# Macaron layer: two SwiGLU blocks around a state-space and attention mixer

A Trainium2 kernel in Tile, and a series of changes to it. Each change is traced through the code, then its result is given.

The kernel keeps a 256-token activation `x` transposed in SBUF and runs a half-weighted SwiGLU block, a mixer with an S5 state-space branch and causal attention, a second SwiGLU block and a final norm. Weights arrive in units of eight 128×128 tiles through a staging pool; ScalarE and VectorE split each unit into a high and a low part in a five-deep ring, and `mm3` issues three matmuls per weight tile. The RMS norm is computed apart from the matmuls: `norm` turns the sums of squares in `acc` into per-token factors `inv_tm`, and `spread` broadcasts them into `inv`, which later multiplies the matmul outputs. PSUM is divided into `ps_m` and `ps_a` with three slots each and `ps_s` with two, while the S5 tables are built from a generator between the column tiles of the first SwiGLU block. Semaphores are generated from the recorded reads and writes, and a tile takes its slot at its first write.

## The inputs

The reference program's inputs, by name, type and shape:

~~~text
x: float32 [1, 256, 1024]
ffn1_norm: float32 [1, 1024]
ffn1_w_gate: float32 [1, 1024, 2816]
ffn1_w_up: float32 [1, 1024, 2816]
ffn1_w_down: float32 [1, 2816, 1024]
mix_norm: float32 [1, 1024]
w_in: float32 [1, 1024, 4096]
ssm_a_re: float32 [1, 32, 64]
ssm_a_im: float32 [1, 32, 64]
ssm_b_re: float32 [1, 32, 64, 16]
ssm_b_im: float32 [1, 32, 64, 16]
ssm_c_re: float32 [1, 32, 16, 64]
ssm_c_im: float32 [1, 32, 16, 64]
ssm_d: float32 [1, 512]
ssm_log_dt: float32 [1, 32]
glu_w: float32 [1, 512, 512]
glu_b: float32 [1, 512]
w_branch_ssm: float32 [1, 512, 1024]
w_branch_attn: float32 [1, 512, 1024]
w_out: float32 [1, 1024, 1024]
ffn2_norm: float32 [1, 1024]
ffn2_w_gate: float32 [1, 1024, 2816]
ffn2_w_up: float32 [1, 1024, 2816]
ffn2_w_down: float32 [1, 2816, 1024]
final_norm: float32 [1024]
~~~

## The kernel

This version passes the check below.

~~~python
import math
from contextlib import ExitStack
import numpy as np
import concourse.bass as bass
import concourse.tile as tile
from concourse import mybir
from concourse._compat import with_exitstack
F32 = mybir.dt.float32
F32R = mybir.dt.float32r
I32 = mybir.dt.int32
AF = mybir.ActivationFunctionType
ALU = mybir.AluOpType
AX = mybir.AxisListType
PSUM = bass.MemoryType.PSUM
T = 256
D = 1024
KD = D // 128
FF = 2816
KF = FF // 128
SW = 512
NH = 8
HD = 64
NGP = 16
NC = 64
UT = 8
RB = 5
FH1, FH2 = 2, 1
RMS_EPS = 1e-6
NEG = -1e30
MAGIC = 12582912.0
TWO_PI = 2.0 * math.pi
C1 = 6.28125
C2 = math.floor((TWO_PI - C1) * 2.0 ** 18) / 2.0 ** 18
C3 = TWO_PI - C1 - C2
PI_LO = 3.1415925
TURN = 6.283185
EXP_C = [1.9875691500e-4, 1.3981999507e-3, 8.3334519073e-3, 4.1665795894e-2, 1.6666665459e-1, 5.0000001201e-1, 1.0]
RSQRT_MAGIC = float(0x5F1FFFF9)
RSQRT_A = 0.703952253
RSQRT_B = 2.38924456
_COLS = {}
_off = 0
for _n, _w in (("ident", 128), ("mask", 128), ("cos", T), ("sin", T), ("chunk", NC), ("eye32", 32),
               ("glub", 4), ("d", 4), ("are", NGP), ("aim", NGP), ("ldt", NGP)):
    _COLS[_n] = (_off, _off + _w)
    _off += _w
CONST_W = _off
@with_exitstack
def hybrid_layer(ctx: ExitStack, tc: tile.TileContext, xT, wst, consts, bc, out):
    nc = tc.nc
    V, S, G, PE = nc.vector, nc.scalar, nc.gpsimd, nc.tensor
    NU = wst.shape[0]
    cp = ctx.enter_context(tc.tile_pool(name="cp", bufs=1))
    ring = ctx.enter_context(tc.tile_pool(name="ring", bufs=RB))
    stg = ctx.enter_context(tc.tile_pool(name="stg", bufs=4))
    ev = ctx.enter_context(tc.tile_pool(name="ev", bufs=2))
    ps_m = ctx.enter_context(tc.tile_pool(name="ps_m", bufs=3, space=PSUM))
    ps_s = ctx.enter_context(tc.tile_pool(name="ps_s", bufs=2, space=PSUM))
    ps_a = ctx.enter_context(tc.tile_pool(name="ps_a", bufs=3, space=PSUM))
    ctx.enter_context(tc.manual_schedule())
    def tt(out, a, b, op=ALU.mult, eng=None):
        (eng or V).tensor_tensor(out=out, in0=a, in1=b, op=op)
    def ts(out, a, s1, op0, s2=None, op1=None, eng=None):
        if op1 is None:
            (eng or V).tensor_scalar(out=out, in0=a, scalar1=s1, scalar2=None, op0=op0)
        else:
            (eng or V).tensor_scalar(out=out, in0=a, scalar1=s1, scalar2=s2, op0=op0, op1=op1)
    def stt(out, a, s, b, op0, op1):
        V.scalar_tensor_tensor(out=out, in0=a, scalar=s, in1=b, op0=op0, op1=op1)
    def act(out, a, func=AF.Copy, **kw):
        S.activation(out=out, in_=a, func=func, **kw)
    xg = cp.tile([128, 4 * KD + KD * T], F32, name="xg")
    gn = xg[:, 0:4 * KD].rearrange("p (a k) -> p a k", a=4)
    x = xg[:, 4 * KD:].rearrange("p (k t) -> p k t", k=KD)
    cst = cp.tile([128, CONST_W], F32, name="cst")
    def const(n):
        return cst[:, _COLS[n][0]:_COLS[n][1]]
    ident = const("ident")
    ones = cp.tile([128, 128], F32, name="ones")
    V.memset(ones, 1.0)
    warm = cp.tile([128, 1], F32, name="warm")
    act(warm, ones[:, 0:1], AF.Silu)
    halfpi = cp.tile([128, 1], F32, name="halfpi")
    V.memset(halfpi, math.pi / 2)
    inv = cp.tile([128, T], F32, name="inv")
    inv_tm = cp.tile([128, 2], F32, name="inv_tm")
    nrm = cp.tile([128, 2, 2], F32, name="nrm")
    acc = cp.tile([128, T], F32, name="acc")
    staged, split = {}, {}
    state = {"load": 0, "hi": 0, "lo": 0, "back": 0, "at": -1}
    LA = RB - 1
    def cuts(n):
        return [0, 256, 512, 1024] if n == 0 else [0, 512, 1024] if n == 1 else [0, 1024]
    def load(n, i):
        if i == 0:
            staged[n] = stg.tile([128, UT * 128], F32, name="stage", tag="stage")
        c = slice(*cuts(n)[i:i + 2])
        nc.sync.dma_start(out=staged[n][:, c], in_=wst[n, :, c])
    def hi(n, i):
        if i == 0:
            split[n] = [ring.tile([128, UT * 128], F32R, name="wh", tag="wh"), None]
            split.pop(n - RB, None)
        c = slice(*cuts(n)[i:i + 2])
        act(split[n][0][:, c], staged[n][:, c])
    def lo(n, i):
        if i == 0:
            split[n][1] = ring.tile([128, UT * 128], F32R, name="wl", tag="wl")
        c = slice(*cuts(n)[i:i + 2])
        tt(split[n][1][:, c], staged[n][:, c], split[n][0][:, c], ALU.subtract)
    def load_to(u):
        while state["load"] <= min(u, NU - 1):
            load(state["load"], 0)
            state["load"] += 1
    def split_hi(u):
        while state["hi"] <= min(u, NU - 1):
            load_to(state["hi"])
            hi(state["hi"], 0)
            state["hi"] += 1
    def split_lo(u):
        while state["lo"] <= min(u, NU - 1):
            split_hi(state["lo"])
            lo(state["lo"], 0)
            staged.pop(state["lo"])
            state["lo"] += 1
    deferred = []
    hooks = {}
    def weight(n, cnt=1):
        u, s = divmod(n, UT)
        if u > state["at"]:
            state["at"] = u
            split_hi(u + LA - state["back"])
            split_lo(u + LA - 1 - state["back"])
            load_to(u + LA + 2)
            while deferred:
                deferred.pop(0)()
            if u in hooks:
                hooks.pop(u)()
        h, lo = split[u]
        return h[:, s * 128:(s + cnt) * 128], lo[:, s * 128:(s + cnt) * 128]
    pos = [0]
    def mm3(ps, n, xh, xl, start, stop):
        wh, wl = weight(n)
        PE.matmul(ps, wh, xh, start=start, stop=False)
        PE.matmul(ps, wh, xl, start=False, stop=False)
        PE.matmul(ps, wl, xh, start=False, stop=stop)
    def gemm(xh, xl, nk, ps=None):
        if ps is None:
            ps = ps_m.tile([128, T], F32, name="mm", tag="mm")
        for k in range(nk):
            mm3(ps, pos[0] + k, xh[:, k, :], xl[:, k, :], k == 0, k == nk - 1)
        pos[0] += nk
        return ps
    xh = cp.tile([128, KD, T], F32R, name="xh")
    xl = cp.tile([128, KD, T], F32R, name="xl")
    def split_x(k, g):
        act(xh[:, k, :], x[:, k, :], scale=gn[:, g, k:k + 1])
        stt(xl[:, k, :], x[:, k, :], gn[:, g, k:k + 1], xh[:, k, :], ALU.mult, ALU.subtract)
    def square(k, first, last=False):
        dst = acc if first else ev.tile([128, T], F32, name="sq", tag="sq")
        act(dst, x[:, k, :], AF.Square)
        if not first:
            tt(acc, acc, dst, ALU.add, eng=V if last else G)
    def norm(extra=None):
        pss = [ps_a.tile([128, 1], F32, name="nps", tag="at") for _ in range(2)]
        terms = [acc] if extra is None else [acc, extra]
        for n, a in enumerate(terms):
            for i in range(2):
                for o in (0, 64):
                    PE.matmul(pss[i][o:o + 64, :], a[:, i * 128 + o:i * 128 + o + 64], ones[:, 0:1],
                              start=n == 0, stop=n == len(terms) - 1)
        v, t, y = nrm[:, 0, :], nrm[:, 1, :], inv_tm
        for i in range(2):
            ts(v[:, i:i + 1], pss[i], 1.0 / D, ALU.mult, RMS_EPS, ALU.add)
        ts(y.bitcast(I32), v.bitcast(I32), -0.5, ALU.mult, RSQRT_MAGIC, ALU.add)
        tt(t, y, y)
        tt(t, t, v)
        stt(y, t, RSQRT_B, y, ALU.subtract, ALU.mult)
        tt(t, y, y)
        stt(t, t, RSQRT_A * RSQRT_A, v, ALU.mult, ALU.mult)
        ts(v, t, -0.375 * RSQRT_A, ALU.mult, 1.25 * RSQRT_A, ALU.add)
        tt(v, v, t)
        stt(y, v, 1.875 * RSQRT_A, y, ALU.subtract, ALU.mult)
    def spread(copy=True):
        dg = ev.tile([128, 2, 128], F32, name="dg", tag="sq")
        ps = ps_a.tile([128, T], F32, name="ips", tag="at")
        for i in range(2):
            ts(dg[:, i, :], ident, inv_tm[:, i:i + 1], ALU.mult)
        PE.matmul(ps, ones, dg.rearrange("p a b -> p (a b)"), start=True, stop=True)
        act(inv, ps)
        return ps
    def psum(i):
        if i % 2:
            return ps_a.tile([128, T], F32, name="mma", tag="at")
        return ps_m.tile([128, T], F32, name="mm", tag="mm")
    def ffn(pool, bg, parts, norm_at, done):
        kh = KF // parts
        for f in range(parts):
            ah = pool.tile([128, kh, T], F32R, name="ah", tag="ah")
            al = pool.tile([128, kh, T], F32R, name="al", tag="al")
            def finish(j, gs, up):
                tt(gs, gs, up)
                act(ah[:, j, :], gs)
                deferred.append(lambda o=al[:, j, :], a=gs, b=ah[:, j, :]: tt(o, a, b, ALU.subtract))
            def gated(gp):
                gs = ev.tile([128, T], F32, name="gs", tag="gs")
                tt(gs, gp, inv)
                act(gs, gs, AF.Silu)
                return gs
            for j in range(kh):
                if f == 0 and j < 2:
                    if j == 0:
                        first = [psum(i) for i in range(4)]
                        for k in range(KD):
                            for i in range(4):
                                mm3(first[i], pos[0], xh[:, k, :], xl[:, k, :], k == 0, k == KD - 1)
                                pos[0] += 1
                            if k == norm_at:
                                norm()
                        if norm_at is None:
                            norm()
                        spread()
                    gs = gated(first[2 * j])
                    finish(j, gs, first[2 * j + 1])
                else:
                    gs = gated(gemm(xh, xl, KD, psum(0)))
                    finish(j, gs, gemm(xh, xl, KD, psum(1)))
                bg(1.5)
            for m in range(KD):
                ps = gemm(ah, al, kh)
                t = ev.tile([128, T], F32, name="dn", tag="sg")
                stt(t, ps, 0.5, inv, ALU.mult, ALU.mult)
                tt(x[:, m, :], t, x[:, m, :], ALU.add)
                if f == parts - 1:
                    done(m)
                bg(0.8)
    def s5_build(pool, tab):
        bct = pool.tile([128, 4, NGP, 32], F32, name="bct")
        def fetch():
            nc.sync.dma_start(out=cst, in_=consts)
            nc.sync.dma_start(out=bct, in_=bc.rearrange("p (a g n) -> p a g n", a=4, g=NGP))
        hooks[2] = fetch
        br, bi, cr, ci = (bct[:, i] for i in range(4))
        sm = pool.tile([128, 48, NGP], F32, name="sm")
        ki = pool.tile([128, NGP], I32, name="ki")
        names = {}
        def s(n):
            if n not in names:
                names[n] = len(names)
            return sm[:, names[n], :]
        def pts(out, a, s1, op0, s2=None, op1=None):
            ts(out, a, s1, op0, s2, op1, eng=G)
        def ptt(out, a, b, op=ALU.mult):
            tt(out, a, b, op, eng=G)
        def pstt(out, a, s1, b, op0, op1):
            pts(s("tmp"), a, s1, op0)
            ptt(out, s("tmp"), b, op1)
        def exp(dst, src):
            a, b, r, p = s("ea"), s("eb"), s("er"), s("ep")
            pts(a, src, 88.0, ALU.min, -87.0, ALU.max)
            pts(b, a, 1.0 / math.log(2.0), ALU.mult, MAGIC, ALU.add)
            pts(b, b, MAGIC, ALU.subtract)
            pstt(r, b, -0.693359375, a, ALU.mult, ALU.add)
            pstt(r, b, 2.12194440e-4, r, ALU.mult, ALU.add)
            pts(p, r, EXP_C[0], ALU.mult)
            for c in EXP_C[1:]:
                pstt(p, p, c, r, ALU.add, ALU.mult)
            pts(p, p, 1.0, ALU.add)
            pts(ki, b, 127.0, ALU.add, 8388608.0, ALU.mult)
            ptt(dst, p, ki.bitcast(F32))
        def reduce(dst, src, t):
            pts(t, src, 1.0 / TWO_PI, ALU.mult, MAGIC, ALU.add)
            pts(t, t, MAGIC, ALU.subtract)
            pstt(dst, t, -C1, src, ALU.mult, ALU.add)
            pstt(dst, t, -C2, dst, ALU.mult, ALU.add)
            pstt(dst, t, -C3, dst, ALU.mult, ALU.add)
        yield 0.0
        are, aim = const("are"), const("aim")
        dt, y, t = s("dt"), s("y"), s("t")
        exp(dt, const("ldt"))
        ptt(t, aim, dt)
        reduce(y, t, s("k"))
        phi = s("phi")
        pts(t, y, 4.0, ALU.mult)
        reduce(phi, t, s("k"))
        pts(y, y, PI_LO, ALU.min, -PI_LO, ALU.max)
        u, uh, ul = s("u"), s("uh"), s("ul")
        pts(u, phi, 1.0 / TWO_PI, ALU.mult)
        pts(uh, u, 48.0, ALU.add)
        pts(uh, uh, 48.0, ALU.subtract)
        ptt(ul, u, uh, ALU.subtract)
        yk = s("yk")
        ptt(t, are, dt)
        mag = s("mag")
        exp(mag, t)
        den = s("den")
        ptt(den, are, are)
        ptt(t, aim, aim)
        ptt(den, den, t, ALU.add)
        sn, cs = s("sn"), s("cs")
        yield 8.0
        act(yk, y, AF.Abs)
        act(sn, y, AF.Sin)
        act(cs, yk, AF.Sin, scale=-1.0, bias=halfpi)
        m2, m4 = s("m2"), s("m4")
        ptt(m2, mag, mag)
        ptt(m4, m2, m2)
        pr, pi = {}, {}
        for d in range(1, 5):
            pr[d], pi[d] = s(f"pr{d}"), s(f"pi{d}")
        ptt(pr[1], mag, cs)
        ptt(pi[1], mag, sn)
        def cmul(o, a, b):
            ptt(s("q1"), pr[a], pr[b])
            ptt(s("q2"), pi[a], pi[b])
            ptt(s("q3"), pr[a], pi[b])
            ptt(s("q4"), pi[a], pr[b])
            ptt(pr[o], s("q1"), s("q2"), ALU.subtract)
            ptt(pi[o], s("q3"), s("q4"), ALU.add)
        nr, fr, fi = s("nr"), s("fr"), s("fi")
        V.reciprocal(out=den, in_=den)
        pts(nr, pr[1], -1.0, ALU.add)
        ptt(s("q1"), nr, are)
        ptt(s("q2"), pi[1], aim)
        ptt(s("q3"), pi[1], are)
        ptt(s("q4"), nr, aim)
        ptt(s("q1"), s("q1"), s("q2"), ALU.add)
        ptt(s("q3"), s("q3"), s("q4"), ALU.subtract)
        ptt(fr, s("q1"), den)
        ptt(fi, s("q3"), den)
        cmul(2, 1, 1)
        cmul(3, 2, 1)
        cmul(4, 2, 2)
        npr, npi = {}, {}
        for d in range(1, 5):
            npr[d], npi[d] = s(f"npr{d}"), s(f"npi{d}")
            pts(npr[d], pr[d], -1.0, ALU.mult)
            pts(npi[d], pi[d], -1.0, ALU.mult)
        shape = [128, NGP, NC]
        t1 = pool.tile(shape, F32, name="t1", tag="t1")
        t2 = pool.tile(shape, F32, name="t2", tag="t2")
        ch = const("chunk")[:, None, :].to_broadcast(shape)
        C = tab.tile(shape, F32, name="rotc", tag="rotc")
        Sn = tab.tile(shape, F32, name="rots", tag="rots")
        tt(C, uh[:, :, None].to_broadcast(shape), ch)
        yield 1.2
        tt(Sn, ul[:, :, None].to_broadcast(shape), ch)
        yield 1.2
        tt(t1, C, Sn, ALU.add)
        yield 1.2
        ts(t1, t1, MAGIC, ALU.add, MAGIC, ALU.subtract)
        yield 0.7
        tt(t1, C, t1, ALU.subtract)
        yield 1.2
        tt(t1, t1, Sn, ALU.add)
        yield 1.2
        act(t2, t1, AF.Abs)
        act(Sn, t1, AF.Sin, scale=TURN)
        act(C, t2, AF.Sin, scale=-TURN, bias=halfpi)
        M4 = tab.tile(shape, F32, name="m4t", tag="m4t")
        G.tensor_copy(M4, m4[:, :, None].to_broadcast(shape))
        G.memset(M4[:, :, 0:1], 0.0)
        yield 0.1
        w = [128, NGP, 32]
        q1 = pool.tile(w, F32, name="q1", tag="t1")
        q2 = pool.tile(w, F32, name="q2", tag="t2")
        def bcast(a):
            return a[:, :, None].to_broadcast(w)
        def cpair(dst, ar, ai, br_, bi_, op):
            n = ar.shape[1]
            a1, a2 = q1[:, :n], q2[:, :n]
            tt(a1, ar, br_)
            tt(a2, ai, bi_)
            tt(dst, a1, a2, op)
        bbr = pool.tile(w, F32, name="bbr")
        bbi = pool.tile(w, F32, name="bbi")
        cpair(bbr, br, bi, bcast(fr), bcast(fi), ALU.subtract)
        yield 1.9
        cpair(bbi, bi, br, bcast(fr), bcast(fi), ALU.add)
        yield 1.9
        Rt = [tab.tile([128, NGP, 128], F32, name=f"rt{i}", tag=f"rt{i}") for i in range(2)]
        Rp = pool.tile([128, 8, 4, 32], F32, name="rp")
        CA = [tab.tile([128, NGP, 5, 32], F32, name=f"ca{i}") for i in range(2)]
        Tt = tab.tile([128, NGP, 4, 32], F32, name="tt")
        G.memset(Tt, 0.0)
        def fill_r(part, half):
            sl = slice(8 * half, 8 * half + 8)
            w8 = [128, 8, 32]
            def b8(a):
                return a[:, sl, None].to_broadcast(w8)
            for e in range(4):
                o = Rp[:, :, 3 - e, :]
                if e == 0:
                    act(o, (bbr, bbi)[part][:, sl])
                elif part == 0:
                    cpair(o, bbr[:, sl], bbi[:, sl], b8(pr[e]), b8(pi[e]), ALU.subtract)
                else:
                    cpair(o, bbr[:, sl], bbi[:, sl], b8(pi[e]), b8(pr[e]), ALU.add)
                yield 1.0 if e else 0.1
        def turn_r(part, half):
            for b in range(2):
                ps = ps_s.tile([128, 4, 128], F32, name="rps", tag="s5")
                for i in range(4):
                    PE.transpose(ps[:, i, :], Rp[:, 4 * b + i].rearrange("p a b -> p (a b)"), ident)
                g0 = 8 * half + 4 * b
                act(Rt[part][:, g0:g0 + 4, :], ps)
                yield 0.3
        g1 = pool.tile(w, F32, name="g1")
        g2 = pool.tile(w, F32, name="g2")
        def fill_c(part):
            for e in range(5):
                o = CA[part][:, :, e, :]
                if e == 0:
                    ts(o, (cr, ci)[part], 1.0 if part == 0 else -1.0, ALU.mult, eng=G)
                    continue
                ptt(g1, cr, bcast((pr, npi)[part][e]))
                ptt(g2, ci, bcast((pi, npr)[part][e]))
                ptt(o, g1, g2, (ALU.subtract, ALU.add)[part])
        fill_c(0)
        fill_c(1)
        for part in range(2):
            for half in range(2):
                yield from fill_r(part, half)
                yield 2.0
                yield from turn_r(part, half)
        kps = ps_s.tile([128, 4, 128], F32, name="kps", tag="s5")
        for j in range(4):
            for part in range(2):
                for q in range(4):
                    PE.matmul(kps[32 * q:32 * q + 32, j, :], (bbr, bbi)[part][:, 4 * j + q, :],
                              CA[part][:, 4 * j + q, 0:4, :].rearrange("p a b -> p (a b)"),
                              start=part == 0, stop=part == 1)
        yield 1.9
        ed = pool.tile([128, 4, 32], F32, name="ed")
        tt(ed, const("eye32")[:, None, :].to_broadcast([128, 4, 32]),
           const("d")[:, :, None].to_broadcast([128, 4, 32]))
        tt(kps[:, :, 0:32], kps[:, :, 0:32], ed, ALU.add)
        yield 1.9
        Tv = Tt.rearrange("p (j q) t n -> p j q (t n)", q=4)
        for q in range(4):
            for sh in range(4):
                act(Tv[32 * sh:32 * sh + 32, :, q, 32 * sh:128], kps[32 * q:32 * q + 32, :, 0:128 - 32 * sh])
            yield 0.5
        tab_out.update(C=C, S=Sn, M4=M4, Rt=Rt, CA=CA, T=Tt)
    tab_out = {}
    def mixer(pool, tab):
        C, Sn, M4, Rt, CA, Tt = (tab_out[n] for n in ("C", "S", "M4", "Rt", "CA", "T"))
        def token_major(name, side):
            acc2 = [ps_m.tile([128, 512], F32, name=name, tag="mm") for _ in range(2)]
            for k in range(KD):
                wh, wl = weight(pos[0], 4)
                for i in range(2):
                    sl = slice(i * 128, (i + 1) * 128)
                    PE.matmul(acc2[i], xh[:, k, sl], wh, start=k == 0, stop=False)
                    PE.matmul(acc2[i], xh[:, k, sl], wl, start=False, stop=False)
                    PE.matmul(acc2[i], xl[:, k, sl], wh, start=False, stop=k == KD - 1)
                pos[0] += 4
                if k in side:
                    side[k]()
            return acc2
        up = token_major("up", {2: norm})
        spread()
        cosi, sini = const("cos"), const("sin")
        U = pool.tile([128, NGP, 2, 32], F32, name="U")
        for i in range(2):
            us = pool.tile([128, 512], F32, name="us5", tag="us5", bufs=2)
            act(us, up[i], scale=inv_tm[:, i:i + 1])
            V.transpose(out=U[:, :, i, :], in_=us.rearrange("p (g n) -> p g n", g=NGP))
        Uc = U.rearrange("p g i c -> p g (i c)")
        tt(cosi, cosi, inv)
        tt(sini, sini, inv)
        Wr = pool.tile([128, NGP, NC], F32, name="Wr", tag="Wr")
        Wi = pool.tile([128, NGP, NC], F32, name="Wi", tag="Wi")
        W2r, W2i = Wr, Wi
        X = tab.tile([128, 2, NGP, NC], F32, name="X", tag="rt0")
        Xr, Xi = X[:, 0], X[:, 1]
        G.memset(Xr[:, :, 0:1], 0.0)
        G.memset(Xi[:, :, 0:1], 0.0)
        def enter_state(h):
            sl = slice(8 * h, 8 * h + 8)
            bp = [ps_s.tile([128, 8, NC], F32, name="bps", tag="s5") for _ in range(2)]
            for g2 in range(2):
                o = slice(64 * g2, 64 * g2 + 64)
                for gp in range(8):
                    for part in range(2):
                        PE.matmul(bp[part][o, gp, :], Rt[part][:, 8 * h + gp, o], Uc[:, 8 * h + gp, :],
                                  start=True, stop=True)
            t1 = pool.tile([128, 8, NC], F32, name="z1", tag="z1", bufs=2)
            t2 = pool.tile([128, 8, NC], F32, name="z2", tag="z2", bufs=2)
            tt(t1, bp[0], C[:, sl])
            tt(t2, bp[1], Sn[:, sl])
            tt(Wr[:, sl], t1, t2, ALU.add)
            t1 = pool.tile([128, 8, NC], F32, name="z1", tag="z1", bufs=2)
            t2 = pool.tile([128, 8, NC], F32, name="z2", tag="z2", bufs=2)
            tt(t1, bp[1], C[:, sl])
            tt(t2, bp[0], Sn[:, sl])
            tt(Wi[:, sl], t1, t2, ALU.subtract)
        def flat(a):
            return a.rearrange("p g c -> p (g c)")
        def scan(h):
            sl = slice(8 * h, 8 * h + 8)
            for a, b in ((Wr, W2r), (Wi, W2i)):
                V.tensor_tensor_scan(out=flat(b[:, sl]), data0=flat(M4[:, sl]), data1=flat(a[:, sl]), initial=0.0,
                                     op0=ALU.mult, op1=ALU.add)
        def leave_state(h):
            sl = slice(8 * h, 8 * h + 8)
            n = NC - 1
            for dst, a, b, op, eng in ((Xr, W2r, W2i, ALU.subtract, V), (Xi, W2i, W2r, ALU.add, G)):
                t1 = pool.tile([128, 8, NC], F32, name="z1", tag="z1", bufs=2)
                t2 = pool.tile([128, 8, NC], F32, name="z2", tag="z2", bufs=2)
                tt(t1[:, :, 0:n], a[:, sl, 0:n], C[:, sl, 0:n], eng=eng)
                tt(t2[:, :, 0:n], b[:, sl, 0:n], Sn[:, sl, 0:n], eng=eng)
                tt(dst[:, sl, 1:NC], t1[:, :, 0:n], t2[:, :, 0:n], op, eng=eng)
        yt = {}
        def s5_out(j):
            yp = ps_s.tile([128, 4, 4, 32], F32, name="yps", tag="s5")
            ypf = yp.rearrange("p g t n -> p g (t n)")
            for gg in range(4):
                for term in range(3):
                    for par in range(2):
                        gp = 2 * (4 * j + gg) + par
                        if term == 0:
                            l, r = Xr[:, gp, :], CA[0][:, gp, 1:5, :]
                        elif term == 1:
                            l, r = Xi[:, gp, :], CA[1][:, gp, 1:5, :]
                        else:
                            l, r = Uc[:, gp, :], Tt[:, gp]
                        PE.matmul(ypf[64 * par:64 * par + 64, gg, :], l, r.rearrange("p a b -> p (a b)"),
                                  start=term == 0, stop=term == 2)
            yg = pool.tile([128, 4, 4, 32], F32, name="yg", tag="us5", bufs=2)
            act(yg.rearrange("p t g n -> p g t n"), yp, AF.Gelu_apprx_tanh)
            return yg
        def s5_turn(j, yg):
            if j == 0:
                yhl = tab.tile([128, 2, 4, T], F32R, name="yhl", tag="rt1")
                yt["h"], yt["l"] = yhl[:, 0], yhl[:, 1]
                yt["f"] = pool.tile([128, 4, T], F32, name="yf", tag="qks")
            yp = ps_s.tile([128, 4, 2, 2, 32], F32, name="ytp", tag="s5")
            for t in range(4):
                PE.transpose(yp[:, t].rearrange("p a i c -> p (a i c)"), yg[:, t].rearrange("p g n -> p (g n)"), ident)
            sl = slice(2 * j, 2 * j + 2)
            for i in range(2):
                act(yt["f"][:, sl, i * 128:(i + 1) * 128].rearrange("p a (t c) -> p a t c", t=4),
                    yp[:, :, :, i, :].rearrange("p t a c -> p a t c"))
            act(yt["h"][:, sl, :], yt["f"][:, sl, :])
            tt(yt["l"][:, sl, :], yt["f"][:, sl, :], yt["h"][:, sl, :], ALU.subtract)
        raw = {}
        def qk(name):
            raw[name + "s"] = pool.tile([128, 4, T], F32, name=name + "s", tag="qks")
            if name == "q":
                raw["q"] = qz.rearrange("p (m e) t -> p m e t", e=2)[:, :, 0, :]
            else:
                raw["k"] = pool.tile([128, 4, T], F32, name="k", tag="k")
            for m in range(4):
                ps = gemm(xh, xl, KD)
                act(raw[name][:, m, :], ps)
                yield
            for b in range(4):
                o = b ^ 1
                S.dma_start(out=raw[name + "s"][32 * b:32 * b + 32], in_=raw[name][32 * o:32 * o + 32])
            yield
        qz = pool.tile([128, NH, T], F32, name="qz")
        G.memset(qz.rearrange("p (m e) t -> p m e t", e=2)[0:64, :, 1, :], 0.0)
        def rope_q(m):
            t1 = pool.tile([128, T], F32, name="r1", tag="z1", bufs=2)
            t2 = pool.tile([128, T], F32, name="r2", tag="z2", bufs=2)
            tt(t1, raw["q"][:, m, :], cosi)
            tt(t2, raw["qs"][:, m, :], sini, eng=G)
            for e in range(2):
                o = slice(64 * e, 64 * e + 64)
                tt(qz[o, 2 * m + e, :], t1[o], t2[o], ALU.add)
            G.memset(qz[64:128, 2 * m, :], 0.0)
        def rope_k(m):
            t1 = pool.tile([128, T], F32, name="r1", tag="z1", bufs=2)
            t2 = pool.tile([128, T], F32, name="r2", tag="z2", bufs=2)
            tt(t1, raw["k"][:, m, :], cosi)
            tt(t2, raw["ks"][:, m, :], sini, eng=G)
            tt(raw["k"][:, m, :], t1, t2, ALU.add)
        mask = const("mask")
        at = {}
        def scores(h):
            sp = ps_a.tile([128, 3, 128], F32, name="sps", tag="at")
            kt = raw["k"][:, h // 2, :]
            PE.matmul(sp[:, 0, :], qz[:, h, 0:128], kt[:, 0:128], start=True, stop=True)
            PE.matmul(sp[:, 1:3, :].rearrange("p a b -> p (a b)"), qz[:, h, 128:256], kt, start=True, stop=True)
            dg = sp[:, 0:3:2, :]
            tt(dg, dg, mask[:, None, :].to_broadcast([128, 2, 128]), ALU.add)
            mx = ev.tile([128, 2], F32, name="mx", tag="mx")
            V.tensor_reduce(out=mx[:, 0:1], in_=sp[:, 0, :], axis=AX.X, op=ALU.max)
            V.tensor_reduce(out=mx[:, 1:2], in_=sp[:, 1:3, :].rearrange("p a b -> p (a b)"), axis=AX.X, op=ALU.max)
            ts(mx, mx, -0.125, ALU.mult)
            pt = pool.tile([128, 3, 128], F32, name="pt", tag="pt", bufs=3)
            sm = ev.tile([128, 2], F32, name="sme", tag="sme")
            act(pt[:, 0, :], sp[:, 0, :], AF.Exp, scale=0.125, bias=mx[:, 0:1], accum_out=sm[:, 0:1])
            act(pt[:, 1:3, :].rearrange("p a b -> p (a b)"), sp[:, 1:3, :].rearrange("p a b -> p (a b)"), AF.Exp,
                scale=0.125, bias=mx[:, 1:2], accum_out=sm[:, 1:2])
            return pt, sm
        def normalise(pt, sm):
            V.reciprocal(out=sm, in_=sm)
            act(pt[:, 0, :], pt[:, 0, :], scale=sm[:, 0:1])
            act(pt[:, 1:3, :], pt[:, 1:3, :], scale=sm[:, 1:2])
        def turn_p(pt):
            pp = ps_a.tile([128, 3, 128], F32, name="ptp", tag="at")
            for b in range(3):
                PE.transpose(pp[:, b, :], pt[:, b, :], ident)
            pq = pool.tile([128, 3, 128], F32, name="pq", tag="pq", bufs=3)
            act(pq, pp)
            return pq
        def pv(m, pqs):
            op = ps_a.tile([128, T], F32, name="ops", tag="at")
            for e in range(2):
                h = 2 * m + e
                PE.matmul(op[64 * e:64 * e + 64, :], at["v"][:, 0, 64 * h:64 * h + 64],
                          pqs[e][:, 0:2, :].rearrange("p a b -> p (a b)"), start=True, stop=False)
            for e in range(2):
                h = 2 * m + e
                PE.matmul(op[64 * e:64 * e + 64, 128:256], at["v"][:, 1, 64 * h:64 * h + 64],
                          pqs[e][:, 2, :], start=False, stop=True)
            act(at["h"][:, m, :], op)
            tt(at["l"][:, m, :], op, at["h"][:, m, :], ALU.subtract)
        sgb = pool.tile([128, KD, T], F32, name="sgb")
        at["h"] = at["l"] = None
        pend, pqs, ygs = {}, {}, {}
        gq = qk("q")
        gk = qk("k")
        for m in range(3):
            next(gq)
        enter_state(0)
        next(gq)
        next(gq)
        enter_state(1)
        scan(0)
        for m in range(4):
            next(gk)
            rope_q(m)
            if m == 1:
                scan(1)
        next(gk)
        def score(h):
            pend[h] = scores(h)
        def turn(h):
            pqs[h] = turn_p(pend.pop(h)[0])
        def norm_p(h):
            normalise(*pend[h])
        def weigh(m):
            pv(m, [pqs.pop(2 * m), pqs.pop(2 * m + 1)])
        def s5(j):
            ygs[j] = s5_out(j)
        vp = token_major("vp", {1: lambda: rope_k(0), 2: lambda: rope_k(1), 3: lambda: rope_k(2), 4: lambda: rope_k(3),
                                6: lambda: score(0)})
        at["v"] = tab.tile([128, 2, 512], F32, name="vsb", tag="m4t")
        score(1)
        norm_p(0)
        for i in range(2):
            act(at["v"][:, i, :], vp[i], scale=inv_tm[:, i:i + 1])
        leave_state(0)
        leave_state(1)
        at["h"] = tab.tile([128, 4, T], F32R, name="oh", tag="rotc")
        at["l"] = tab.tile([128, 4, T], F32R, name="ol", tag="rots")
        side = {m: [] for m in range(8)}
        for m in range(8):
            if m in (3, 5, 7):
                side[m] += [(weigh, (m - 3) // 2)]
            side[m] += [(turn, m)]
            if m < 6:
                side[m] += [(score, m + 2)]
            if m < 7:
                side[m] += [(norm_p, m + 1)]
        side[4] += [(s5, 0)]
        side[5] += [(s5, 1)]
        side[6] += [(lambda h: s5_turn(h, ygs[h]), 0)]
        side[7] += [(lambda h: s5_turn(h, ygs[h]), 1)]
        for m in range(8):
            ps = gemm(xh, xl, KD)
            tt(sgb[:, m, :], ps, inv)
            for f, h in side[m]:
                f(h)
        zh = pool.tile([128, 4, T], F32R, name="zh", tag="Wr")
        zl = pool.tile([128, 4, T], F32R, name="zl", tag="Wi")
        for m in range(4):
            ps = gemm(yt["h"], yt["l"], 4)
            if m == 0:
                weigh(3)
            for q in (2 * m, 2 * m + 1):
                act(sgb[:, q, :], sgb[:, q, :], AF.Sigmoid)
            sg = ev.tile([128, T], F32, name="sg", tag="sg")
            act(sg, ps, AF.Sigmoid, bias=const("glub")[:, m:m + 1])
            tt(sg, sg, yt["f"][:, m, :])
            act(zh[:, m, :], sg)
            tt(zl[:, m, :], sg, zh[:, m, :], ALU.subtract)
        for m in range(8):
            ps = gemm(at["h"], at["l"], 4)
            tt(sgb[:, m, :], sgb[:, m, :], ps)
        gs = {}
        def gate(m):
            ps = gemm(xh, xl, KD)
            gs[m] = ev.tile([128, T], F32, name="gs", tag="gs")
            tt(gs[m], ps, inv)
            act(gs[m], gs[m], AF.Sigmoid)
        gate(0)
        for m in range(8):
            if m < 7:
                gate(m + 1)
            ps = gemm(zh, zl, 4)
            t = gs.pop(m)
            tt(t, t, ps)
            tt(sgb[:, m, :], t, sgb[:, m, :], ALU.add)
            for q in ([m] if m == 7 else range(7) if m == 6 else []):
                act(xh[:, q, :], sgb[:, q, :])
                tt(xl[:, q, :], sgb[:, q, :], xh[:, q, :], ALU.subtract)
    def load_x(k0, k1):
        c = slice(0 if k0 == 0 else 4 * KD + k0 * T, 4 * KD + k1 * T)
        nc.sync.dma_start(out=xg[:, c], in_=xT[:, c])
    load_x(0, 1)
    load(0, 0)
    load(0, 1)
    load_x(1, 2)
    load(0, 2)
    load_x(2, 4)
    load(1, 0)
    load(1, 1)
    load_x(4, 6)
    load(2, 0)
    load_x(6, 8)
    load(3, 0)
    for k, parts in ((0, ((0, 0), (0, 1))), (1, ((0, 2),)), (2, ((1, 0),)), (3, ((1, 1),)), (4, ()), (5, ((2, 0),)),
                     (6, ()), (7, ((3, 0),))):
        split_x(k, 0)
        for n, i in parts:
            hi(n, i)
            lo(n, i)
        if k >= 4:
            square(k - 4, k == 4, True)
    for k in range(4, KD):
        square(k, False, True)
    state.update(load=4, hi=4, lo=4)
    def idle(n):
        pass
    with tc.tile_pool(name="tab", bufs=1) as tab:
        with tc.tile_pool(name="f1", bufs=1) as f1:
            gen = s5_build(f1, tab)
            next(gen)
            def after_ffn1(m):
                split_x(m, 1)
                square(m, m == 0, m == KD - 1)
            owed = [0.0]
            def bg(budget):
                owed[0] += budget
                while owed[0] > 0:
                    owed[0] -= next(gen, 1e9)
            ffn(f1, bg, FH1, None, after_ffn1)
            for _ in gen:
                pass
        with tc.tile_pool(name="mx", bufs=1) as mxp:
            mixer(mxp, tab)
            for m in range(8):
                ps = gemm(xh, xl, KD)
                tt(x[:, m, :], ps, x[:, m, :], ALU.add)
                square(m, m == 0, m == KD - 1)
    with tc.tile_pool(name="f2", bufs=1) as f2:
        for k in range(KD):
            split_x(k, 2)
        last = ev.tile([128, T], F32, name="last", tag="us")
        def after_ffn2(m):
            if m < KD - 1:
                square(m, m == 0)
            else:
                tt(last, x[:, m, :], x[:, m, :])
            act(x[:, m, :], x[:, m, :], scale=gn[:, 3, m:m + 1])
        ffn(f2, idle, FH2, 4, after_ffn2)
        norm(last)
        ips = spread()
        for k in range(KD):
            tt(x[:, k, :], x[:, k, :], *((inv, ALU.mult, G) if k in (2, 5, 7) else (ips,)))
        for k in range(0, KD, 2):
            nc.sync.dma_start(out=out[:, k:k + 2, :], in_=x[:, k:k + 2, :])
def _perm():
    col = np.arange(T)
    i, r = np.divmod(col, 128)
    s, c = np.divmod(r, 32)
    return i * 128 + 4 * c + s
def _feature_perm():
    f = np.arange(SW)
    ft, r = np.divmod(f, 128)
    j, par = np.divmod(ft, 2)
    gg, n = np.divmod(r, 32)
    gp = 2 * (4 * j + gg) + par
    return gp * 32 + n
def _tiles(w):
    k, n = w.shape
    return w.reshape(k // 128, 128, n // 128, 128).transpose(0, 2, 1, 3)
def kernel(**inputs):
    import concourse.bacc as _bacc
    from concourse.bass_utils import run_bass_kernel_spmd as _run
    a = {n: np.asarray(v) for n, v in inputs.items()}
    perm, fp = _perm(), _feature_perm()
    def cols(w):
        t = _tiles(w)
        return t.transpose(1, 0, 2, 3).reshape(-1, 128, 128)
    def rows(w):
        return _tiles(w).reshape(-1, 128, 128)
    def swiglu_w(n, parts):
        kh = KF // parts
        g, u = _tiles(a[n + "_w_gate"][0]), _tiles(a[n + "_w_up"][0])
        gu = np.stack([g.transpose(1, 0, 2, 3), u.transpose(1, 0, 2, 3)], axis=1)
        dn = a[n + "_w_down"][0]
        seq = []
        for f in range(parts):
            part = gu[f * kh:(f + 1) * kh]
            if f == 0:
                seq.append(part[:2].transpose(2, 0, 1, 3, 4).reshape(-1, 128, 128))
                part = part[2:]
            seq += [part.reshape(-1, 128, 128), cols(dn[f * kh * 128:(f + 1) * kh * 128])]
        return seq
    wi = a["w_in"][0]
    o = np.cumsum([0, SW, NH * HD, NH * HD, NH * HD, D, D])
    wu, wq, wk, wv, wgs, wga = (wi[:, o[i]:o[i + 1]] for i in range(6))
    glu = a["glu_w"][0][fp][:, fp]
    gates = cols(wgs).reshape(KD, KD, 128, 128)
    branch = cols(a["w_branch_ssm"][0][fp]).reshape(KD, 4, 128, 128)
    mixed = [gates[0]]
    for m in range(KD):
        mixed += [gates[m + 1], branch[m]] if m < KD - 1 else [branch[m]]
    stream = swiglu_w("ffn1", FH1) + [
        rows(wu), cols(wq), cols(wk), rows(wv), cols(wga), cols(glu),
        cols(a["w_branch_attn"][0])] + mixed + [cols(a["w_out"][0])] + swiglu_w("ffn2", FH2)
    wst = np.concatenate(stream, axis=0)
    nu = wst.shape[0] // UT
    wst = np.ascontiguousarray(wst.reshape(nu, UT, 128, 128).transpose(0, 2, 1, 3)).reshape(nu, 128, UT * 128)
    xT = a["x"][0][perm].T.reshape(KD, 128, T).transpose(1, 0, 2).reshape(128, -1)
    gains = np.concatenate([a[n].reshape(KD, 128).T for n in ("ffn1_norm", "mix_norm", "ffn2_norm", "final_norm")], axis=1)
    pos = perm.astype(np.float32)
    freq = (np.float32(10000.0) ** (-np.arange(0, HD, 2, dtype=np.float32) / np.float32(HD))).astype(np.float32)
    ang = (pos[None, :] * freq[:, None]).astype(np.float32)
    cos, sin = np.cos(ang), np.sin(ang)
    p128 = perm[:128]
    mask = np.where(p128[None, :] <= p128[:, None], np.float32(0.0), np.float32(NEG))
    def pairs(w):
        return np.broadcast_to(w, (NGP * 2, 64)).reshape(NGP, 128).T
    parts = {
        "ident": np.eye(128), "mask": mask, "cos": np.tile(cos, (4, 1)),
        "sin": np.concatenate([-sin, sin, -sin, sin]), "chunk": np.broadcast_to(np.arange(NC), (128, NC)),
        "eye32": np.tile(np.eye(32), (4, 1)), "glub": a["glu_b"][0][fp].reshape(4, 128).T,
        "d": a["ssm_d"][0].reshape(4, 128).T, "are": pairs(a["ssm_a_re"][0]), "aim": pairs(a["ssm_a_im"][0]),
        "ldt": pairs(a["ssm_log_dt"][0][:, None]),
    }
    consts = np.concatenate([parts[n].astype(np.float32) for n in _COLS], axis=1)
    def padded(w):
        z = np.zeros((NGP, 2, 64, 2, 16), np.float32)
        w = w.reshape(NGP, 2, 64, 16)
        for g in range(2):
            z[:, g, :, g, :] = w[:, g]
        return z.reshape(NGP, 128, 32).transpose(1, 0, 2).reshape(128, -1)
    bc = np.concatenate([padded(a["ssm_b_re"][0]), padded(a["ssm_b_im"][0]),
                         padded(a["ssm_c_re"][0].transpose(0, 2, 1)), padded(a["ssm_c_im"][0].transpose(0, 2, 1))], axis=1)
    host = {"xT": np.concatenate([gains, xT], axis=1), "wst": wst, "consts": consts, "bc": bc}
    nc = _bacc.Bacc("TRN2", target_bir_lowering=False, num_devices=1)
    arrays, args = {}, []
    for n, v in host.items():
        v = np.ascontiguousarray(v, dtype=np.float32)
        arrays[f"in_{n}_dram"] = v
        args.append(nc.dram_tensor(f"in_{n}_dram", v.shape, F32, kind="ExternalInput").ap())
    args.append(nc.dram_tensor("out_0_dram", (128, KD, T), F32, kind="ExternalOutput").ap())
    with tile.TileContext(nc) as tc:
        hybrid_layer(tc, *args)
    r = _run(nc, [arrays], core_ids=[0])
    got = r.results[0]["out_0_dram"]
    y = np.empty((T, D), np.float32)
    y[perm] = got.transpose(2, 1, 0).reshape(T, D)
    return y.reshape(1, T, D)
~~~

## The check

Each version is built for the chip and then run in the instruction-level simulator with its race detector on. The run must end, and the outputs must be finite and agree with the reference within bounds. A version can fail by a data race (a PSUM bank conflict among them), a semaphore race, a deadlock, NaN or inf, wrong values, a read of memory that it has not written, or a refusal by the build. The simulator fills memory that was never written with NaN and refuses most reads of bytes that still belong to an earlier tile. Tile gives a tile its slot at its first write; tiles of one tag take their slots in the order in which the code first writes them, while other ready work may be reordered; a deadlock over slots is found when the kernel is built.

## Change 1, to the kernel above

~~~diff
--- before.py
+++ after.py
@@ -143,11 +143,13 @@
         PE.matmul(ps, wh, xh, start=start, stop=False)
         PE.matmul(ps, wh, xl, start=False, stop=False)
         PE.matmul(ps, wl, xh, start=False, stop=stop)
-    def gemm(xh, xl, nk, ps=None):
+    def gemm(xh, xl, nk, ps=None, side={}):
         if ps is None:
             ps = ps_m.tile([128, T], F32, name="mm", tag="mm")
         for k in range(nk):
             mm3(ps, pos[0] + k, xh[:, k, :], xl[:, k, :], k == 0, k == nk - 1)
+            if k in side:
+                side[k]()
         pos[0] += nk
         return ps
     xh = cp.tile([128, KD, T], F32R, name="xh")
@@ -160,9 +162,13 @@
         act(dst, x[:, k, :], AF.Square)
         if not first:
             tt(acc, acc, dst, ALU.add, eng=V if last else G)
-    def norm(extra=None):
-        pss = [ps_a.tile([128, 1], F32, name="nps", tag="at") for _ in range(2)]
-        terms = [acc] if extra is None else [acc, extra]
+    def norm(extra=None, pool=ps_a, tag="at"):
+        if extra is None:
+            ps = pool.tile([128, 2], F32, name="nps", tag=tag)
+            pss, terms = [ps[:, 0:1], ps[:, 1:2]], [acc]
+        else:
+            pss = [ps_a.tile([128, 1], F32, name="nps", tag="at") for _ in range(2)]
+            terms = [acc, extra]
         for n, a in enumerate(terms):
             for i in range(2):
                 for o in (0, 64):
@@ -180,9 +186,9 @@
         ts(v, t, -0.375 * RSQRT_A, ALU.mult, 1.25 * RSQRT_A, ALU.add)
         tt(v, v, t)
         stt(y, v, 1.875 * RSQRT_A, y, ALU.subtract, ALU.mult)
-    def spread(copy=True):
+    def spread(pool=ps_a, tag="at"):
         dg = ev.tile([128, 2, 128], F32, name="dg", tag="sq")
-        ps = ps_a.tile([128, T], F32, name="ips", tag="at")
+        ps = pool.tile([128, T], F32, name="ips", tag=tag)
         for i in range(2):
             ts(dg[:, i, :], ident, inv_tm[:, i:i + 1], ALU.mult)
         PE.matmul(ps, ones, dg.rearrange("p a b -> p (a b)"), start=True, stop=True)
@@ -202,7 +208,7 @@
                 act(ah[:, j, :], gs)
                 deferred.append(lambda o=al[:, j, :], a=gs, b=ah[:, j, :]: tt(o, a, b, ALU.subtract))
             def gated(gp):
-                gs = ev.tile([128, T], F32, name="gs", tag="gs")
+                gs = ev.tile([128, T], F32, name="gs", tag="gs", bufs=3)
                 tt(gs, gp, inv)
                 act(gs, gs, AF.Silu)
                 return gs
@@ -214,13 +220,21 @@
                             for i in range(4):
                                 mm3(first[i], pos[0], xh[:, k, :], xl[:, k, :], k == 0, k == KD - 1)
                                 pos[0] += 1
-                            if k == norm_at:
-                                norm()
-                        if norm_at is None:
-                            norm()
-                        spread()
+                            if norm_at is not None and k == norm_at:
+                                norm(None, ps_s, "s5")
+                            if norm_at is not None and k == norm_at + 2:
+                                spread(ps_s, "s5")
+                    if norm_at is None:
+                        continue
                     gs = gated(first[2 * j])
                     finish(j, gs, first[2 * j + 1])
+                elif f == 0 and j == 2 and norm_at is None:
+                    gate = gemm(xh, xl, KD, psum(0))
+                    norm(None, ps_s, "s5")
+                    up = gemm(xh, xl, KD, psum(1), {5: lambda: spread(ps_s, "s5")})
+                    first += [gate, up]
+                    for i in range(3):
+                        finish(i, gated(first[2 * i]), first[2 * i + 1])
                 else:
                     gs = gated(gemm(xh, xl, KD, psum(0)))
                     finish(j, gs, gemm(xh, xl, KD, psum(1)))
@@ -458,7 +472,6 @@
                     side[k]()
             return acc2
         up = token_major("up", {2: norm})
-        spread()
         cosi, sini = const("cos"), const("sin")
         U = pool.tile([128, NGP, 2, 32], F32, name="U")
         for i in range(2):
@@ -466,8 +479,6 @@
             act(us, up[i], scale=inv_tm[:, i:i + 1])
             V.transpose(out=U[:, :, i, :], in_=us.rearrange("p (g n) -> p g n", g=NGP))
         Uc = U.rearrange("p g i c -> p g (i c)")
-        tt(cosi, cosi, inv)
-        tt(sini, sini, inv)
         Wr = pool.tile([128, NGP, NC], F32, name="Wr", tag="Wr")
         Wi = pool.tile([128, NGP, NC], F32, name="Wi", tag="Wi")
         W2r, W2i = Wr, Wi
@@ -622,7 +633,11 @@
         pend, pqs, ygs = {}, {}, {}
         gq = qk("q")
         gk = qk("k")
-        for m in range(3):
+        next(gq)
+        spread()
+        tt(cosi, cosi, inv)
+        tt(sini, sini, inv)
+        for m in range(2):
             next(gq)
         enter_state(0)
         next(gq)
@@ -693,7 +708,7 @@
         gs = {}
         def gate(m):
             ps = gemm(xh, xl, KD)
-            gs[m] = ev.tile([128, T], F32, name="gs", tag="gs")
+            gs[m] = ev.tile([128, T], F32, name="gs", tag="gs", bufs=3)
             tt(gs[m], ps, inv)
             act(gs[m], gs[m], AF.Sigmoid)
         gate(0)
@@ -759,7 +774,7 @@
     with tc.tile_pool(name="f2", bufs=1) as f2:
         for k in range(KD):
             split_x(k, 2)
-        last = ev.tile([128, T], F32, name="last", tag="us")
+        last = f2.tile([128, T], F32, name="last")
         def after_ffn2(m):
             if m < KD - 1:
                 square(m, m == 0)
~~~

The change postpones the first feed-forward block's gating to its third column tile, packs `norm`'s sums into one PSUM tile, and moves the mixer's `spread` and rope scaling into the query projection. Two things are to be checked: whether six accumulators in `first`, with `ps_s` holding the norm tiles, can keep their slots until `inv` exists, and whether every reader of `cosi` and `sini` follows their scaling.

In the first block `norm_at` is None, so `j` 0 and 1 reach `continue`. `first[0]`, `first[2]` and `gate` take the three `mm` slots; `first[1]`, `first[3]` and `up` take the three `at` slots. `nps` and `ips` take the two `s5` slots, so eight banks serve eight tiles. Each matmul into the packed `nps` both starts and stops, so nothing accumulates across the two columns of its bank. `spread` runs after `k` 5 of `up`, and its `act(inv, ps)` precedes the first `gated`. The three `gs` tiles fill `bufs=3`. The six accumulators use 48 weight tiles, units 0 to 5, so the next `weight` call enters unit 6 and issues the deferred subtractions before a fourth `gs` is written. The second block calls `norm` at `k` 4 and `spread` at `k` 6, ahead of its gating.

`cosi` and `sini` are scaled after the first `next(gq)`, by an `inv` made from the `inv_tm` of the `norm` inside `token_major("up", {2: norm})`. `qk` copies columns without them. Their readers are `rope_q`, called after the first `next(gk)`, and `rope_k`, called inside `token_major("vp", ...)`. Both follow the scaling, as do `sgb` and `gate`, which read `inv`.

Verdict: it passes the check.

Result: the version passed the check.

## Change 2, on top of change 1

~~~diff
--- before.py
+++ after.py
@@ -220,21 +220,13 @@
                             for i in range(4):
                                 mm3(first[i], pos[0], xh[:, k, :], xl[:, k, :], k == 0, k == KD - 1)
                                 pos[0] += 1
-                            if norm_at is not None and k == norm_at:
-                                norm(None, ps_s, "s5")
-                            if norm_at is not None and k == norm_at + 2:
-                                spread(ps_s, "s5")
-                    if norm_at is None:
-                        continue
+                            if k == norm_at:
+                                norm()
+                        if norm_at is None:
+                            norm()
+                        spread()
                     gs = gated(first[2 * j])
                     finish(j, gs, first[2 * j + 1])
-                elif f == 0 and j == 2 and norm_at is None:
-                    gate = gemm(xh, xl, KD, psum(0))
-                    norm(None, ps_s, "s5")
-                    up = gemm(xh, xl, KD, psum(1), {5: lambda: spread(ps_s, "s5")})
-                    first += [gate, up]
-                    for i in range(3):
-                        finish(i, gated(first[2 * i]), first[2 * i + 1])
                 else:
                     gs = gated(gemm(xh, xl, KD, psum(0)))
                     finish(j, gs, gemm(xh, xl, KD, psum(1)))
@@ -472,6 +464,7 @@
                     side[k]()
             return acc2
         up = token_major("up", {2: norm})
+        spread()
         cosi, sini = const("cos"), const("sin")
         U = pool.tile([128, NGP, 2, 32], F32, name="U")
         for i in range(2):
~~~

The change returns `norm` and `spread` in `ffn` to right after the first four accumulators and adds a `spread()` after `token_major("up", ...)`, keeping the later one. Two things are to be checked: whether `ps_a` can give slots to `nps` and `ips` while `first[1]` and `first[3]` are held, and whether both mixer `spread` calls leave the same `inv` for its readers.

In `ffn`, `first[1]` and `first[3]` hold two of the three `at` slots. `norm()` without `extra` writes one `[128, 2]` tile, which takes the third. Its only readers are the two `ts(v[:, i:i + 1], pss[i], ...)` calls, which need nothing beyond the `acc` matmuls. `ips` is first written by a matmul on `dg`; `dg` needs `inv_tm`, and `inv_tm` needs those two reads, so the slot is free when `ips` asks for it. `act(inv, ps)` is the last use of `ips` there, so `up` of column 2 also finds a slot. The second block's `norm()` at `k` 4 uses the same three slots, and in both blocks `spread()` precedes `gated`.

In the mixer, `inv_tm` is written by the `norm` at `k` 2 of `token_major("up", {2: norm})` and by no other call until the second block. Both `spread()` calls therefore broadcast the same factors, and their two writes of `inv` carry equal values. `tt(cosi, cosi, inv)`, `tt(sini, sini, inv)`, `sgb` and `gate` all read `inv` after the second write. Each call's `dg` and `ips` is released by its own matmul and its own `act`.

Verdict: it passes the check.

Result: the version passed the check.

## Change 3, to the kernel above

~~~diff
--- before.py
+++ after.py
@@ -160,9 +160,13 @@
         act(dst, x[:, k, :], AF.Square)
         if not first:
             tt(acc, acc, dst, ALU.add, eng=V if last else G)
-    def norm(extra=None):
-        pss = [ps_a.tile([128, 1], F32, name="nps", tag="at") for _ in range(2)]
-        terms = [acc] if extra is None else [acc, extra]
+    def norm(extra=None, pool=ps_a, tag="at"):
+        if extra is None:
+            ps = pool.tile([128, 2], F32, name="nps", tag=tag)
+            pss, terms = [ps[:, 0:1], ps[:, 1:2]], [acc]
+        else:
+            pss = [ps_a.tile([128, 1], F32, name="nps", tag="at") for _ in range(2)]
+            terms = [acc, extra]
         for n, a in enumerate(terms):
             for i in range(2):
                 for o in (0, 64):
~~~

The change makes `norm` without `extra` use two columns of one PSUM tile instead of two tiles, and adds `pool` and `tag` parameters. Two things are to be checked: whether the sums in column 0 survive the `start=True` matmuls that write column 1 of the same bank, and whether `norm(last)` still accumulates its two tiles in separate banks.

Without `extra`, `terms` is `[acc]`, so each of the four matmuls has `start` and `stop` both true. Column 0 is written on partitions 0–63 and 64–127, then column 1 on the same halves. The Trainium skill's page "PSUM — Partial Sum Buffer" states that such a first matmul clears the `has_written` bits of its bank and quadrants, not the data. Column 1 thus clears the bits of column 0 and leaves its sums, and no later matmul adds to column 0. The two `ts(v[:, i:i + 1], pss[i], ...)` reads find complete sums. In `ffn` the single tile sits beside `first[1]` and `first[3]`, three tiles in the three `at` slots.

`norm(last)` passes `extra` and takes the other branch: two `[128, 1]` tiles, each padded to a bank. For each tile, `n` 0 starts on two disjoint quadrant pairs and `n` 1 adds with `start` false. The starts of `pss[1]` reach only its own bank, so the bits of `pss[0]` stay set and its second term accumulates. The up-projection tiles were consumed before the down projection, so both tiles have `at` slots.

Verdict: it passes the check.

Result: the version passed the check.

## Change 4, on top of change 1

~~~diff
--- before.py
+++ after.py
@@ -220,10 +220,12 @@
                             for i in range(4):
                                 mm3(first[i], pos[0], xh[:, k, :], xl[:, k, :], k == 0, k == KD - 1)
                                 pos[0] += 1
-                            if norm_at is not None and k == norm_at:
-                                norm(None, ps_s, "s5")
+                            if k == norm_at:
+                                norm()
                             if norm_at is not None and k == norm_at + 2:
-                                spread(ps_s, "s5")
+                                spread()
+                        if norm_at is None:
+                            norm()
                     if norm_at is None:
                         continue
                     gs = gated(first[2 * j])
~~~

The change moves the second feed-forward block's `norm` and `spread` tiles to `ps_a` and adds a `norm()` after the first block's four accumulators, keeping the later one. Two things are to be checked: whether `nps`, `ips` and `up` can get `ps_a` slots while `first[1]` and `first[3]` are held, and whether the repeated `norm` leaves a correct `inv_tm` before `spread` reads it.

In both blocks `first[1]` and `first[3]` hold two of the three `at` slots. In the first block the added `norm()` puts its `[128, 2]` tile in the third. Its readers, two `ts(v[:, i:i + 1], pss[i], ...)` calls, need only the `acc` matmuls, so the slot is released and `up` takes it; the later `nps` and `ips` use the two `s5` slots. In the second block `norm()` comes at `k` 4 and `spread()` at `k` 6. `ips` is written from `dg`, which needs `inv_tm`, which needs those same reads, so `nps` has released the slot by then. `act(inv, ps)` frees it again for the `up` of column 2.

Between the two `norm` calls of the first block `acc` is not written; `square` next runs from `after_ffn1`, in the down projection. The second call rewrites `v` from PSUM and starts `y` afresh with `ts(y.bitcast(I32), v.bitcast(I32), ...)`, so nothing carries over from the earlier factors and it yields the same `inv_tm`. `spread(ps_s, "s5")` runs after `k` 5 of `up`, behind that recomputation, and fills `inv` before the three `gated` calls.

Verdict: it passes the check.

Result: the version passed the check.
